# A change to a kernel

A Trainium2 kernel in raw Bass. Each change is traced through the code before it is run; then its result is given, and at the end why.

## The inputs

From the reference program:

~~~python
D_MODEL = 4096
BATCH = 1
SEQ = 256
DEPTH = 1
CHUNK = 64
WINDOW = 128
WIN_CHUNKS = WINDOW // CHUNK
ATTN_HEAD_DIM = 128
ATTN_Q_HEADS = D_MODEL // 256
ATTN_KV_HEADS = ATTN_Q_HEADS // 4
ATTN_WIDTH = ATTN_Q_HEADS * ATTN_HEAD_DIM
KV_WIDTH = ATTN_KV_HEADS * ATTN_HEAD_DIM
HGRN_HEADS = D_MODEL // 256
HGRN_EXPAND = 128
HGRN_HEAD_V = 128
HGRN_WIDTH = HGRN_HEADS * HGRN_EXPAND
HGRN_V_WIDTH = HGRN_HEADS * HGRN_HEAD_V
SPLITS = (ATTN_WIDTH, KV_WIDTH, KV_WIDTH, ATTN_WIDTH,
          HGRN_WIDTH, HGRN_WIDTH, HGRN_V_WIDTH, HGRN_V_WIDTH,
          D_MODEL, D_MODEL)
N_IN = int(sum(SPLITS))
SPLIT_POINTS = tuple(int(p) for p in np.cumsum(SPLITS)[:-1])
EPS = 1e-6
kernel_name = "hybrid_swa_sink_hgrn2_gated_merge"
_drawn_inputs = setup_inputs
def setup_inputs(seed: int = 0) -> dict:
    key = jax.random.key(seed)
    ks = jax.random.split(key, 10)
    f32 = jnp.float32
    x = jax.random.normal(ks[0], (BATCH, SEQ, D_MODEL), f32)
    norm_gain = 1.0 + 0.02 * jax.random.normal(ks[1], (DEPTH, D_MODEL), f32)
    w_in = jax.random.normal(ks[2], (DEPTH, D_MODEL, N_IN), f32) * D_MODEL ** -0.5
    attn_sinks = 0.5 * jax.random.normal(ks[3], (DEPTH, ATTN_Q_HEADS), f32)
    lb_logits = jax.random.normal(ks[4], (DEPTH + 1, HGRN_WIDTH), f32)
    hgrn_norm_gain = 1.0 + 0.02 * jax.random.normal(ks[5], (DEPTH, HGRN_V_WIDTH), f32)
    w_up_attn = jax.random.normal(ks[6], (DEPTH, ATTN_WIDTH, D_MODEL), f32) * ATTN_WIDTH ** -0.5
    w_up_hgrn = jax.random.normal(ks[7], (DEPTH, HGRN_V_WIDTH, D_MODEL), f32) * HGRN_V_WIDTH ** -0.5
    w_out = jax.random.normal(ks[8], (DEPTH, D_MODEL, D_MODEL), f32) * D_MODEL ** -0.5
    final_norm_gain = 1.0 + 0.02 * jax.random.normal(ks[9], (D_MODEL,), f32)
    return {"x": x, "norm_gain": norm_gain, "w_in": w_in, "attn_sinks": attn_sinks,
            "lb_logits": lb_logits, "hgrn_norm_gain": hgrn_norm_gain,
            "w_up_attn": w_up_attn, "w_up_hgrn": w_up_hgrn, "w_out": w_out,
            "final_norm_gain": final_norm_gain}
def setup_inputs(seed=0):
    import zlib
    import numpy as np
    out = dict(_drawn_inputs(seed))
    spreads = {}
    factors = {'norm_gain': 5.871, 'attn_sinks': 8.0, 'hgrn_norm_gain': 8.0, 'final_norm_gain': 2.81}
    for name, (base, spread) in spreads.items():
        noise = np.random.default_rng([zlib.crc32(name.encode()), seed]).standard_normal(out[name].shape)
        drawn = base * np.exp(spread * noise) if base else spread * noise
        out[name] = __import__('jax').numpy.asarray(drawn.astype(out[name].dtype))
    for name, factor in factors.items():
        out[name] = (out[name] * factor).astype(out[name].dtype)
    return out
~~~

## The kernel

This version passes the check below. Parts that the changes do not touch are left out, as marked.

~~~python
from contextlib import ExitStack
import concourse.bass as bass
from concourse import mybir
P = 128
F32 = mybir.dt.float32
F32R = mybir.dt.float32r
ALU = mybir.AluOpType
ACT = mybir.ActivationFunctionType
AX = mybir.AxisListType
AX_X = AX.X
SEQ = 256
TT = SEQ // P
D = 4096
KT = D // P
HD = 128
HEADS = 16
KVH = 4
GH = 4
GROUPS = HEADS // GH
CHUNK = 64
CHUNKS = SEQ // CHUNK
BLK = GH * HD
WID = HEADS * HD
UT = WID // P
NB = D // BLK
# ... lines 26 to 42 left out
T_AM = T_DIAG + P
T_SCAN = T_AM + P + SEEN
T_ID = T_SCAN + SEQ
# ... lines 46 to 51 left out
FINAL = [0, BLK] + [D - BLK - i * 2 * BLK for i in (2, 1, 0)] + [D]
# ... lines 53 to 56 left out
N_HG = GROUPS * 4 * KT
N_KV = N_HG + 2 * KT
N_AT = N_KV + GROUPS * 2 * KT
N_GATE = 2 * KT + 2 * UT
N_MERGE = N_AT + NB * N_GATE
LEVEL_ARGS = [22, 23, 24, 25, 26]
# ... lines 63 to 68 stand in the diff
Y_FROM = 4
HG_STAGE = 12
HG_COPY = 16
Y_AT = [0, 2] + [GH * (j - 1) for j in range(2, NB)]
def count(base, per=0, it=0):
    def c(k=0, unit=1):
        if isinstance(it, int):
            return (base + per * it + k) // unit
        assert per % unit == 0
        return it * (per // unit) + (base + k) // unit
    return c
def build(nc, x, norm_gain, w_in, attn_sinks, lb_logits, hgrn_norm_gain, w_up_attn, w_up_hgrn,
          w_out, final_norm_gain, tables, out):
    ctx = ExitStack()
    with ctx:
        def sb(name, shape, dt=F32):
            return ctx.enter_context(nc.sbuf_tensor(name, shape, dt))
        def sem(name):
            return ctx.enter_context(nc.semaphore(name))
        raw = sb("raw", [P, RING, 2, BLK])
        w_hi = sb("w_hi", [P, RING, BLK], F32R)
        w_lo = sb("w_lo", [P, RING, BLK], F32R)
        h_hi = sb("h_hi", [P, KT, SEQ], F32R)
        h_lo = sb("h_lo", [P, KT, SEQ], F32R)
        region_base = nc.sbuf_base
        sb("branch_region", [P, 4 * UT * SEQ])
        proj_base = nc.sbuf_base
        sb("proj_region", [P, NB * GH * SEQ])
        k_att = sb("k_att", [P, GH, SEQ])
        v_att = sb("v_att", [P, TT, BLK])
        tab = sb("tab", [P, T_ALL])
        vec = sb("vec", [P, 80])
        lb = sb("lb", [P, HEADS])
        oml = sb("oml", [P, HEADS])
        sink = sb("sink", [P, HEADS])
# ... lines 104 to 109 stand in the diff
            for s in shape[1:]:
                n *= s
            return nc.alloc_sbuf_tensor_at(name, shape, dt, offset=base), base + n
        a_hi, b1 = at(region_base, "a_hi", [P, UT, SEQ], F32R)
        a_lo, b2 = at(b1, "a_lo", [P, UT, SEQ], F32R)
        b_hi, b3 = at(b2, "b_hi", [P, UT, SEQ], F32R)
        b_lo, _ = at(b3, "b_lo", [P, UT, SEQ], F32R)
        decay, q = at(region_base, "decay", [P, L_X + 1, SEQ])
        lev_m, q = at(q, "lev_m", [P, NL + 1, P])
        at_m, q = at(q, "at_m", [P, TT, P])
        fg, q = at(q, "fg", [P, SEQ])
        kf, q = at(q, "kf", [P, SEQ])
        gl, q = at(q, "gl", [P, SEQ])
        qn, q = at(q, "qn", [P, TT, NEAR])
        cross, q = at(q, "cross", [P, P])
        osq, q = at(q, "osq", [P, TT, HD])
        msq, q = at(q, "msq", [P, 8])
        rs, q = at(q, "rs", [P, 8])
        bb, q = at(q, "bb", [P, TT, HD])
        turn_h, q = at(q, "turn_h", [P, TT, BLK])
        land_h, q = at(q, "land_h", [P, GH, SEQ])
        assert q <= b2
        x_in, q = at(region_base, "x_in", [P, TT, D])
        vrow, q = at(q, "vrow", [80, P])
        lbw, q = at(q, "lbw", [P, 80])
        xr, q = at(region_base, "xr", [P, TT, D])
        fgain, q = at(q, "fgain", [P, D])
        sq_o, q = at(q, "sq_o", [P, BLK])
        proj, _ = at(proj_base, "proj", [P, NB, GH * SEQ])
        sq_x, q = at(proj_base, "sq_x", [P, SQ])
        sq_v, q = at(q, "sq_v", [P, SQ])
        warm, q = at(q, "warm", [P, P])
        q = proj_base + 4 * 4 * GH * SEQ
# ... lines 143 to 157 stand in the diff
        lev = ctx.enter_context(nc.psum_tensor("lev", [P, 2 * 512], F32))
        mis = ctx.enter_context(nc.psum_tensor("mis", [P, 512], F32))
        outp = ctx.enter_context(nc.psum_tensor("outp", [P, 512], F32))
        w_landed = [sem(f"w_landed{i}") for i in range(RING)]
        hi_ready = sem("hi_ready")
        lo_ready = sem("lo_ready")
        pe_done = sem("pe_done")
        tile0_done = sem("tile0_done")
        ident_in, tab_in, vec_in, sink_in = sem("ident_in"), sem("tab_in"), sem("vec_in"), sem("sink_in")
        x_landed = [sem(f"x_landed{i}") for i in range(len(X_CUTS) - 1)]
        eps_set, warm_set = sem("eps_set"), sem("warm_set")
        xsq, xsq_v = sem("xsq"), sem("xsq_v")
        xs_sum, xs_root, xs_rs = sem("xs_sum"), sem("xs_root"), sem("xs_rs")
        x_tr, h_hi_done, h_lo_done = sem("x_tr"), sem("h_hi_done"), sem("h_lo_done")
        vec_tr, vec_ready = sem("vec_tr"), sem("vec_ready")
        lb_chain, lb_exp, lb_ready = sem("lb_chain"), sem("lb_exp"), sem("lb_ready")
        staged = sem("staged")
        f_turned, q_turned, k_turned, qa_turned = sem("f_turned"), sem("q_turned"), sem("k_turned"), sem("qa_turned")
        f_ready, q_ready, qa_ready = sem("f_ready"), sem("q_ready"), sem("qa_ready")
        silu_done, i_copied, v_copied = sem("silu_done"), sem("i_copied"), sem("v_copied")
        fg_done, kf_done, ln_done, g_done = sem("fg_done"), sem("kf_done"), sem("ln_done"), sem("g_done")
        dec_args, dec_done, dec_mul = sem("dec_args"), sem("dec_done"), sem("dec_mul")
        levels_done, cross_done, cross_copied = sem("levels_done"), sem("cross_done"), sem("cross_copied")
        ends_used, masked, att_done = sem("ends_used"), sem("masked"), sem("att_done")
        ho_done, osq_done, root_done, rs_done = sem("ho_done"), sem("osq_done"), sem("root_done"), sem("rs_done")
        bb_done, bb_tr, b_hi_done, b_lo_done = sem("bb_done"), sem("bb_tr"), sem("b_hi_done"), sem("b_lo_done")
# ... lines 184 to 190 stand in the diff
        xr_in = [sem("xr_in0"), sem("xr_in1")]
        res_done, rsq_done, gained = sem("res_done"), sem("rsq_done"), sem("gained")
        fs_sum, fs_root, fs_rs, stored = sem("fs_sum"), sem("fs_root"), sem("fs_rs"), sem("stored")
        fin_0, fin_1 = sem("fin_0"), sem("fin_1")
        ident = tab[:, T_ID:T_ID + P]
# ... lines 196 to 202 left out
        def level_scores(t, i):
# ... lines 204 to 206 left out
            elif i in INNER:
                o = lev[:, t * 512 + (i - 1) * half:t * 512 + i * half]
# ... lines 209 to 215 left out
        def near_scores(t):
            return lev[:, (t + 1) * 512 - NEAR:(t + 1) * 512]
        spots = [lev[:, 0:512], lev[:, 512:1024], mis[:, :], outp[:, :]]
        def heads(slot):
            return proj[:, bass.ds(slot, 1), :].rearrange("p one (h t) -> p (one h) t", h=GH)
        def flat(slot):
# ... lines 222 to 229 stand in the diff
        block = ctx.enter_context(nc.Block())
        @block.sync
        def _(sp):
            sp.dma_start(vrow[0:32, :], norm_gain.rearrange("a (c p) -> (a c) p", p=P)).then_inc(vec_in, 16)
            sp.dma_start(tab[:, T_ID:], tables[:, T_ID:]).then_inc(ident_in, 16)
# ... lines 235 to 237 left out
            def load_steps(n, w, col, steps, first=0):
                with sp.Fori(0, steps // (2 * RING)) as c:
                    for r in range(RING):
                        sp.wait_ge(lo_ready, c * (2 * RING) + n(2 * r - 2 * RING + 2))
                        sp.dma_start(raw[:, r, :, :], w[:, bass.ds(c * (2 * RING) + (first + 2 * r), 2), bass.ds(col, BLK)]
                                     ).then_inc(w_landed[r], 16)
            def load_first(w, col):
                for r in range(RING):
                    load_x(r)
                    sp.dma_start(raw[:, r, :, :], w[:, 2 * r:2 * r + 2, bass.ds(col, BLK)]).then_inc(w_landed[r], 16)
                sp.dma_start(tab[:, 0:T_ID], tables[:, 0:T_ID]).then_inc(tab_in, 16)
                with sp.Fori(1, KT // (2 * RING)) as c:
                    for r in range(RING):
                        sp.wait_ge(lo_ready, c * (2 * RING) + (2 * r - 2 * RING + 2))
                        sp.dma_start(raw[:, r, :, :], w[:, bass.ds(c * (2 * RING) + 2 * r, 2), bass.ds(col, BLK)]
# ... lines 253 to 256 left out
            with sp.Fori(1, GROUPS) as g:
                for b, c0 in enumerate((C_FB, C_QB, C_IB, C_ZB)):
                    load_steps(count(b * KT, 4 * KT, g), w_in_r, g * BLK + c0, KT)
# ... lines 260 to 291 left out
        def _(pe):
# ... lines 293 to 313 left out
            def hgrn_side(k, hd, slot, b, groups):
                if k == 8:
                    pe.wait_ge(dec_mul, hd(1))
                    nc.tensor.matmul(outp[:, SEQ:SEQ + P], decay[:, L_X, 0:P], decay[:, L_X, P:SEQ],
# ... lines 318 to 324 left out
                if k == 20:
# ... lines 326 to 328 left out
                    iv = rows(slot + 2)[:, :, b * HD:(b + 1) * HD]
                    nc.tensor.matmul(outp[:, 0:P], at_m[:, 0, :], iv[:, 0, :], start=True, stop=True)
                    nc.tensor.matmul(outp[:, P:SEQ], at_m[:, 1, :], iv[:, 1, :], start=True, stop=False)
                    m = nc.tensor.matmul(outp[:, P:SEQ], cross[:, :], iv[:, 0, :], start=False, stop=True)
                    m.then_inc(ho_done, 1)
                if k == 28:
                    pe.wait_ge(bb_done, hd(1))
                    for t in range(TT):
                        m = nc.tensor.transpose(mis[:, t * P:(t + 1) * P], bb[:, t, :], ident)
                    m.then_inc(bb_tr, 1)
            def attn_scores(k, hd, g):
                if k == 13:
                    pe.wait_ge(qw_done, hd(1))
# ... lines 342 to 348 stand in the diff
                    for i in range(3):
                        m = nc.tensor.transpose(mis[:, i * P:(i + 1) * P], s_sb[:, i * P:(i + 1) * P], ident)
                    m.then_inc(p_tr, 1)
                if k == 8:
                    pe.wait_ge(pt_copied, hd(1))
                    pe.wait_ge(v_copied, 1)
                    vh = v_att[:, :, bass.ds(g * HD, HD)]
# ... lines 356 to 365 stand in the diff
                    nc.tensor.matmul(mis[:, 0:P], warm[:, :], warm[:, :], start=True, stop=True)
            pe.wait_ge(warm_set, 1)
            keep_warm(WARM)
            pe.wait_ge(vec_in, 48)
            pe.wait_ge(ident_in, 16)
            nc.tensor.transpose(outp[:, 0:80], vrow[0:80, :], ident[0:80, 0:80]).then_inc(vec_tr, 1)
            def input_pair(p):
# ... lines 373 to 377 left out
                for i in range(2):
                    for t in range(TT):
                        kt = 2 * p + i
                        m = nc.tensor.transpose(spots[p % 4][:, (i * TT + t) * P:(i * TT + t + 1) * P],
                                                x_in[:, t, kt * P:(kt + 1) * P], ident)
                m.then_inc(x_tr, 1)
            def hgrn_group(n, g, hd, prev_slot, side):
                before = [(i_copied, g), (silu_done, g), (staged, g * 2 + 1), (staged, g * 2 + 2)]
                for b in range(4):
                    free = before[b] if side or b >= 2 else None
                    for k in range(KT):
                        kk = b * KT + k
                        if not side and b == 0 and k % 2 == 0:
                            pe.wait_ge(h_lo_done, k // 2 + 1)
                        step_r(n, kk, b % 2, h_hi, h_lo, k, k == KT - 1, free)
                        if side:
# ... lines 394 to 400 left out
            with hinted(pe, GROUPS) as g:
                hgrn_group(count(0, 4 * KT, g), g, count(-GH, GH, g), ((g + 1) % 2) * 4, True)
            last_set = ((GROUPS - 1) % 2) * 4
            n = count(N_HG)
            before = [(i_copied, GROUPS), (silu_done, GROUPS), (staged, 2 * GROUPS + 1), (v_copied, 1)]
            for b in range(4):
                for k in range(KT):
# ... lines 408 to 410 left out
                    hgrn_side(k, lambda i, b=b: (GROUPS - 1) * GH + b + i, last_set, b, GROUPS)
# ... lines 412 to 415 left out
            def attn_blocks(n, hd, g):
                before = [(staged, g + (2 * GROUPS + 2)), (silu_done, g + (GROUPS + 1))]
                for b in range(2):
                    for k in range(KT):
                        kk = b * KT + k
# ... lines 421 to 434 stand in the diff
                    pe.wait_ge(a_lo_done, HEADS)
                    pe.wait_ge(b_lo_done, HEADS)
                for k in range(UT):
                    step_r(n, 2 * KT + k, 0, a_hi, a_lo, k, k == UT - 1, (sig_a_done, j + 1))
# ... lines 439 to 441 left out
            with hinted(pe, NB) as j:
                merge(count(N_AT, N_GATE, j), j, False)
            def project(n, before, first):
                for b in range(2):
                    for k in range(KT):
                        if first and b == 0 and k % GH == 0:
                            pe.wait_ge(y_lo_done, k // GH + 1)
                        step_r(n, b * KT + k, b, h_hi, h_lo, k, k == KT - 1, before[b], tile0_done)
            project(count(N_MERGE), [(ya_done, NB), (yb_part, NB)], True)
            with hinted(pe, NB // 2) as m:
                project(count(N_MERGE, 2 * KT, m), [(res_done, m * 4 - 2), (res_done, m * 4)], False)
        @block.scalar
        def _(act):
            def round_step(n, k, fresh=False):
# ... lines 456 to 459 left out
                nc.scalar.activation(w_hi[:, k % RING, :], raw[:, (k // 2) % RING, k % 2, :], ACT.Copy).then_inc(hi_ready, 1)
            def scaled(rows_sb, par, func):
                for t in range(TT):
                    m = nc.scalar.activation(rows_sb[:, t, :], acc[:, par, t * BLK:(t + 1) * BLK], func, scale=small[:, 8 + t:9 + t])
# ... lines 464 to 467 left out
            def hgrn_epilogue(b, par, n_end, slot, g):
                if b == 2:
                    act.wait_ge(pe_done, n_end)
                    scaled(rows(slot + 2), par, ACT.Copy).then_inc(i_copied, 1)
# ... lines 472 to 479 left out
            def hgrn_copy(b, g, slot):
                act.wait_ge(f_turned if b == 0 else q_turned, g + 1)
                nc.scalar.activation(flat(slot + b), land_h[:, :, :].rearrange("p h t -> p (h t)"), ACT.Copy
# ... lines 483 to 491 left out
            def hgrn_side(k, hd, groups, slot, b):
                if k == 13:
                    act.wait_ge(cross_done, hd(1))
                    nc.scalar.activation(cross[:, :], outp[:, SEQ:SEQ + P], ACT.Copy).then_inc(cross_copied, 1)
                if k == 24:
                    act.wait_ge(ho_done, hd(1))
                    for t in range(TT):
                        m = nc.scalar.activation(osq[:, t, :], outp[:, t * P:(t + 1) * P], ACT.Square, scale=SCALE,
                                                 accum_out=msq[:, t:t + 1])
                    m.then_inc(osq_done, 1)
                    act.wait_ge(osq_done, hd(1))
                    nc.scalar.activation(rs[:, 0:TT], msq[:, 0:TT], ACT.Sqrt, bias=eps_t[:, :]).then_inc(root_done, 1)
                if k == 31:
# ... lines 505 to 511 stand in the diff
                    for t in range(TT):
                        nc.scalar.activation(s_sb[:, cuts[t]], s_sb[:, cuts[t]], ACT.Exp, bias=negm[:, t:t + 1],
                                             accum_out=rowsum[:, t:t + 1])
                    nc.scalar.activation(esink[:, 0:TT], negm[:, 0:TT], ACT.Exp, bias=sink[:, bass.ds(hd(0), 1)]).then_inc(p_exp, 1)
# ... lines 516 to 524 stand in the diff
                    nc.scalar.activation(qw[:, :], heads(qslot)[:, b, :], ACT.Copy, scale=SCALE).then_inc(qw_done, 1)
            act.dma_start(vrow[32:64, :], lb_logits.rearrange("a (c p) -> (a c) p", p=P)).then_inc(vec_in, 16)
            act.dma_start(vrow[64:80, :], hgrn_norm_gain.rearrange("a (c p) -> (a c) p", p=P)).then_inc(vec_in, 16)
            act.wait_ge(eps_set, 1)
            nc.scalar.activation(small[:, 0:1], eps_t[:, :], ACT.Sqrt)
# ... lines 530 to 536 left out
            def input_pair(p):
                act.wait_ge(x_tr, p + 1)
                for i in range(2):
                    kt = 2 * p + i
                    m = nc.scalar.activation(h_hi[:, kt, :], spots[p % 4][:, i * SEQ:(i + 1) * SEQ], ACT.Copy, scale=vec[:, kt:kt + 1])
# ... lines 542 to 545 left out
            def hgrn_group(n, hd, g, slot, prev_slot, side, first=False):
                for b in range(4):
                    for k in range(KT):
                        kk = b * KT + k
                        if first and b == 0 and k % 2 == 0 and k // 2 + 1 < KT // 2:
                            input_pair(k // 2 + 1)
                        if first and b == 0:
# ... lines 553 to 574 left out
                        if side:
                            hgrn_side(k, lambda i, b=b: hd(b + i), g, prev_slot, b)
                        if side or b == 3:
                            hgrn_ahead(k, lambda i, b=b: hd(b + 1 + i))
            hgrn_group(count(0), count(-GH, GH, 0), 0, 0, 4, False, first=True)
            with hinted(act, GROUPS) as g:
                hgrn_group(count(0, 4 * KT, g), count(-GH, GH, g), g, (g % 2) * 4, ((g + 1) % 2) * 4, True)
            last_set = ((GROUPS - 1) % 2) * 4
            n = count(N_HG)
            for b in range(4):
                for k in range(KT):
                    if b == 3 and k == 28:
                        act.wait_ge(qa_ready, 1)
                    round_step(n, b * KT + k)
                    if k == HG_STAGE:
                        if b == 0:
                            hgrn_epilogue(3, 1, n(0), last_set, GROUPS)
                        elif b == 1:
                            stage(turn_h, 0, n(KT), ACT.Copy)
                        elif b == 2:
                            act.wait_ge(pe_done, n(2 * KT))
                            scaled(v_att, 1, ACT.Copy).then_inc(v_copied, 1)
                        elif b == 3:
                            act.wait_ge(k_turned, 1)
                            stage(turn_h, 0, n(3 * KT), ACT.Copy)
                    hgrn_side(k, lambda i, b=b: (GROUPS - 1) * GH + b + i, GROUPS, last_set, b)
                    if b < 3:
# ... lines 602 to 608 stand in the diff
                    for k in range(KT):
# ... lines 610 to 615 stand in the diff
                            scaled(rows(((g + 1) % 2) * 2 + 1), 1, ACT.Silu).then_inc(silu_done, 1)
                        if k == 7 and b == 1:
                            stage(turn_a, 0, n(KT), ACT.Copy)
                        if k == QA_FROM + SUBS * SUBS and b == 1:
# ... lines 620 to 629 stand in the diff
            def merge(n, j, side):
# ... lines 631 to 636 stand in the diff
                    if side and k < 2 * KT:
                        h0 = (GROUPS - 1) * GH + k // 16
                        if k < 48:
                            attn_load(k % 16, GROUPS - 1, ((GROUPS - 1) % 2) * 2, k // 16 + 1)
# ... lines 641 to 647 stand in the diff
                    if k == 2 * KT + 3:
                        act.wait_ge(pe_done, n(2 * KT))
                        scaled(sig_b, 1, ACT.Sigmoid).then_inc(sig_b_done, 1)
            merge(count(N_AT), 0, True)
            with hinted(act, NB) as j:
                merge(count(N_AT, N_GATE, j), j, False)
            def project(n, first, a):
                for b in range(2):
                    for k in range(KT):
                        if first and b == 0 and k in Y_AT:
                            j = Y_AT.index(k)
                            act.wait_ge(y_ready, j + 1)
                            nc.scalar.activation(h_hi[:, j * GH:(j + 1) * GH, :], heads(j), ACT.Copy).then_inc(y_hi_done, 1)
                        round_step(n, b * KT + k)
                        if k == 6 and not (first and b == 0):
                            squares(a(b - 1))
            def squares(i):
                for t in range(TT):
                    act.wait_ge(res_done, i * 2 + (t + 1))
                    m = nc.scalar.activation(sq_o[:, :], xr[:, t, bass.ds(i * BLK, BLK)], ACT.Square,
                                             accum_out=ssq[:, t, bass.ds(i, 1)])
# ... lines 669 to 671 left out
            with hinted(act, NB // 2) as m:
                project(count(N_MERGE, 2 * KT, m), False, count(0, 2, m))
            nc.scalar.activation(small[:, 6:7], eps_t[:, :], ACT.Sqrt)
            squares(NB - 1)
# ... lines 676 to 678 left out
            act.wait_ge(gained, NB - 1)
            for i in range(len(FINAL) - 2):
                cols = slice(FINAL[i], FINAL[i + 1])
                nc.scalar.activation(xr[:, 1, cols], xr[:, 1, cols], ACT.Copy, scale=small[:, 5:6]).then_inc(fin_1, 1)
        @block.vector
        def _(dve):
            def rest_step(n, k):
                dve.wait_ge(hi_ready, n(k + 1))
                nc.vector.tensor_tensor(w_lo[:, k % RING, :], raw[:, (k // 2) % RING, k % 2, :],
                                        w_hi[:, k % RING, :].bitcast(F32), ALU.subtract).then_inc(lo_ready, 1)
            def turn_part(dst, rows_sb, i):
                a, q = i // SUBS, i % SUBS
                src = rows_sb[a * SUB:(a + 1) * SUB].rearrange("p t (h q r) -> p q t h r", h=GH, q=SUBS)[:, q]
                to = dst[q * SUB:(q + 1) * SUB].rearrange("p h (t a j) -> p a t h j", t=TT, a=SUBS)[:, a]
                return nc.vector.transpose(to, src)
# ... lines 694 to 698 left out
            def hgrn_ahead(k, hd, f_count, slot, b):
                if k == 18:
# ... lines 701 to 703 left out
                    nc.vector.tensor_scalar(fg[:, :], f, oml[:, bass.ds(hd(0), 1)], lb[:, bass.ds(hd(0), 1)], ALU.mult, ALU.add).then_inc(fg_done, 1)
# ... lines 705 to 709 left out
                if k in LEVEL_ARGS:
# ... lines 711 to 718 left out
                    last = nc.vector.tensor_tensor(dv[:, :, 1, :], gv[:, :, 1, :], mid, ALU.subtract)
                    if i == 4:
                        last.then_inc(dec_args, 1)
                if k == 28:
                    gv = g_view.rearrange("p (c t) -> p c t", t=CHUNK)
                    end = gv[:, :, CHUNK - 1:CHUNK].broadcast_to([P, CHUNKS, CHUNK])
                    nc.vector.tensor_tensor(decay[:, L_END, :].rearrange("p (c t) -> p c t", t=CHUNK), end, gv,
                                            ALU.subtract).then_inc(dec_args, 1)
            def hgrn_side(k, hd, z_count, slot, b):
                if k in range(1, 8):
# ... lines 729 to 731 left out
                    if k == 1:
                        dve.wait_ge(kf_done, hd(1))
                        dve.wait_ge(q_ready, z_count)
# ... lines 735 to 774 left out
                if k == 27:
                    dve.wait_ge(rs_done, hd(1))
                    dve.wait_ge(silu_done, z_count)
                    for t in range(TT):
                        m = nc.vector.scalar_tensor_tensor(bb[:, t, :], outp[:, t * P:(t + 1) * P], rs[:, t:t + 1],
                                                           rows(slot + 3)[:, t, b * HD:(b + 1) * HD], ALU.mult, ALU.mult)
                    m.then_inc(bb_done, 1)
                if k == 31:
                    dve.wait_ge(b_hi_done, hd(1))
# ... lines 784 to 790 stand in the diff
                    nc.vector.tensor_tensor(s_sb[:, cuts[0]], lev[:, 0:P], tab[:, T_AM:T_AM + P], ALU.add)
                    nc.vector.tensor_tensor(s_sb[:, cuts[1]], lev[:, P:P + SEEN], tab[:, T_AM + P:T_AM + P + SEEN], ALU.add
                                            ).then_inc(s_masked, 1)
                if k == 3:
                    dve.wait_ge(s_masked, hd(1))
                    nc.vector.reduce_max(mx[:, 0:1], s_sb[:, cuts[0]], AX_X)
                    nc.vector.reduce_max(mx[:, 1:2], s_sb[:, cuts[1]], AX_X).then_inc(mx_done, 1)
                    dve.wait_ge(mx_done, hd(1))
                    nc.vector.tensor_scalar(negm[:, 0:TT], mx[:, 0:TT], sink[:, bass.ds(hd(0), 1)], -1.0, ALU.max, ALU.mult
                                            ).then_inc(negm_done, 1)
                if k == 6:
                    dve.wait_ge(p_exp, hd(1))
                    nc.vector.tensor_tensor(den[:, 0:TT], rowsum[:, 0:TT], esink[:, 0:TT], ALU.add).then_inc(den_done, 1)
                    dve.wait_ge(den_done, hd(1))
                    nc.vector.reciprocal(rden[:, 0:TT], den[:, 0:TT]).then_inc(rden_done, 1)
                if k == 12:
                    dve.wait_ge(rden_done, hd(1))
# ... lines 808 to 817 stand in the diff
                                            ALU.subtract).then_inc(a_lo_done, 1)
            nc.vector.memset(warm[:, :], 0.0).then_inc(warm_set, 1)
            nc.vector.memset(eps_t[:, :], EPS).then_inc(eps_set, 1)
            dve.wait_ge(vec_tr, 1)
            nc.vector.tensor_copy(vec[:, :], outp[:, 0:80]).then_inc(vec_ready, 1)
# ... lines 823 to 829 left out
            def input_pair(p):
                dve.wait_ge(h_hi_done, p + 1)
                for i in range(2):
                    kt = 2 * p + i
                    m = nc.vector.scalar_tensor_tensor(h_lo[:, kt, :], spots[p % 4][:, i * SEQ:(i + 1) * SEQ], vec[:, kt:kt + 1],
                                                       h_hi[:, kt, :].bitcast(F32), ALU.mult, ALU.subtract)
# ... lines 836 to 840 left out
            def lower_bound(k):
                if k == 1:
# ... lines 843 to 848 left out
                    nc.vector.tensor_tensor(lbw[:, 16:32], l1, lbw[:, 32:48], ALU.subtract).then_inc(lb_chain, 1)
# ... lines 850 to 858 left out
            def hgrn_group(n, hd, g, slot, prev_slot, side):
                for b in range(4):
                    for k in range(KT):
# ... lines 862 to 890 left out
                        if b == 1 and k > HG_STAGE or b == 2 and k < HG_STAGE:
                            hgrn_turn(k, land_h, f_turned, HG_TURN if side else FIRST_TURN)
                        if b == 2 and k > HG_STAGE or b == 3 and k < HG_STAGE:
                            hgrn_turn(k, land_h, q_turned, HG_TURN if side else FIRST_TURN)
                        if side:
                            hgrn_side(k, lambda i, b=b: hd(b + i), g, prev_slot, b)
                        if b == 3:
                            hgrn_ahead(k, lambda i: hd(GH + i), g + 1, slot, 0)
                        elif side:
                            hgrn_ahead(k, lambda i, b=b: hd(b + 1 + i), g, prev_slot, b + 1)
            hgrn_group(count(0), count(-GH, GH, 0), 0, 0, 4, False)
            with hinted(dve, GROUPS) as g:
                hgrn_group(count(0, 4 * KT, g), count(-GH, GH, g), g, (g % 2) * 4, ((g + 1) % 2) * 4, True)
            last_set = ((GROUPS - 1) % 2) * 4
            n = count(N_HG)
            for b in range(4):
                for k in range(KT):
                    if k == HG_COPY + 1 and b == 1:
                        dve.wait_ge(staged, 2 * GROUPS + 1)
                    if k == min(QA_FIRST) and b == 3:
                        dve.wait_ge(staged, 2 * GROUPS + 2)
# ... lines 912 to 914 left out
                    if b == 3:
                        for i in QA_FIRST.get(k, []):
                            m = turn_part(heads(0), turn_h, i)
                            if i == SUBS * SUBS - 1:
                                m.then_inc(qa_ready, 1)
                    hgrn_side(k, lambda i, b=b: (GROUPS - 1) * GH + b + i, GROUPS, last_set, b)
# ... lines 921 to 927 stand in the diff
                    for k in range(KT):
                        kk = b * KT + k
# ... lines 930 to 949 stand in the diff
                        y_turn(k, y_turned)
                    if k == 2 * KT + UT + 3:
                        dve.wait_ge(pe_done, n(2 * KT + UT))
                        dve.wait_ge(sig_a_done, j + 1)
# ... lines 954 to 962 left out
            def y_turn(k, done):
                if Y_FROM <= k < Y_FROM + SUBS * SUBS:
                    m = turn_part(land, y_row, k - Y_FROM)
                    if k == Y_FROM + SUBS * SUBS - 1:
                        m.then_inc(done, 1)
            merge(count(N_AT), 0, True)
            with hinted(dve, NB) as j:
                merge(count(N_AT, N_GATE, j), j, False)
            def residual(i, par, n_end):
                cols = bass.ds(i * BLK, BLK)
                for t in range(TT):
# ... lines 974 to 977 left out
                    nc.vector.tensor_tensor(xr[:, t, cols], xr[:, t, cols], acc[:, par, t * BLK:(t + 1) * BLK], ALU.add
# ... lines 979 to 984 left out
            def project(n, first, a):
                for b in range(2):
                    for k in range(KT):
                        if first and b == 0 and k in Y_AT:
                            j = Y_AT.index(k)
                            dve.wait_ge(y_hi_done, j + 1)
                            nc.vector.tensor_tensor(h_lo[:, j * GH:(j + 1) * GH, :], heads(j),
                                                    h_hi[:, j * GH:(j + 1) * GH, :].bitcast(F32), ALU.subtract).then_inc(y_lo_done, 1)
                        if first and b == 0 and k == Y_FROM:
                            dve.wait_ge(y_done, NB)
# ... lines 995 to 1008 left out
            dve.wait_ge(xr_in[1], (NB // 2) * 32)
            residual(NB - 1, 1, N_MERGE + NB * KT)
            dve.wait_ge(rsq_done, 2 * NB)
# ... lines 1012 to 1014 left out
            dve.wait_ge(gained, NB - 1)
# ... lines 1016 to 1019 left out
            last = slice(D - BLK, D)
# ... lines 1021 to 1027 left out
def constant_tables(np):
# ... lines 1029 to 1035 left out
    for tile in range(TT):
        first = T_AM + tile * P
# ... lines 1038 to 1062 left out
~~~

## The check

Each version is built for the chip and then run in the instruction-level simulator with its race detector on. The run must end, and the outputs must be finite and agree with the reference within bounds. A version can fail by a data race, a semaphore race, a deadlock, NaN or inf, wrong values, a read of memory that it has not written, or a refusal by the build. The simulator fills memory that was never written with NaN and refuses most reads of bytes that still belong to an earlier tile.

## Change 1, to the kernel above

~~~diff
--- before.py
+++ after.py
@@ -63,6 +63,9 @@
 SUB = 32
 SUBS = P // SUB
 HG_TURN = {20: [0], 29: [1], 30: [2, 3], 0: [4], 8: [5, 6, 7], 9: [8, 9, 10], 10: [11, 12, 13], 11: [14, 15]}
+AA_TURN = {29: [0], 30: [1, 2], 31: [3, 4], 0: [5], 1: [6], 4: [7, 8], **{k: [k + 4] for k in range(5, 12)}}
+A_HI_AT = [17, 18, 19, 20]
+A_LO_AT = [20, 21, 24, 25]
 FIRST_TURN = {17: [0, 1], **{k: [k - 16] for k in range(18, KT)}}
 QA_FIRST = {14: [0], 16: [1], 18: [2, 3], 20: [4, 5], 21: [6, 7], 22: [8, 9], 23: [10, 11], 24: [12, 13], 25: [14, 15]}
 QA_FROM = 9
@@ -104,6 +107,12 @@
         ssq = sb("ssq", [P, TT, NB])
         small = sb("small", [P, 16])
         sums = sb("sums", [P, TT, SQ_N])
+        mx = sb("mx", [P, 8])
+        negm = sb("negm", [P, 8])
+        rowsum = sb("rowsum", [P, 8])
+        esink = sb("esink", [P, 8])
+        den = sb("den", [P, 8])
+        rden = sb("rden", [P, 8])
         eps_t = sb("eps_t", [P, 1])
         def at(base, name, shape, dt=F32):
             n = 4
@@ -143,15 +152,9 @@
         s_sb, q = at(q, "s_sb", [P, P + SEQ])
         p_t, q = at(q, "p_t", [P, 3, P])
         qw, q = at(q, "qw", [P, SEQ])
-        aa, q = at(q, "aa", [P, TT, HD])
-        mx, q = at(q, "mx", [P, 8])
-        negm, q = at(q, "negm", [P, 8])
-        rowsum, q = at(q, "rowsum", [P, 8])
-        esink, q = at(q, "esink", [P, 8])
-        den, q = at(q, "den", [P, 8])
-        rden, q = at(q, "rden", [P, 8])
+        aa, q = at(q, "aa", [P, TT, BLK])
         turn_a, q = at(q, "turn_a", [P, TT, BLK])
-        assert q <= proj_base + 4 * NB * GH * SEQ
+        assert q <= proj_base + 4 * (NB - 1) * GH * SEQ
         sig_b = k_att[:, :, :].rearrange("p h t -> p (h t)").rearrange("p (t n) -> p t n", t=TT)
         y_row = v_att
         acc = ctx.enter_context(nc.psum_tensor("acc", [P, 2, 2 * BLK], F32))
@@ -184,7 +187,7 @@
         qw_done, score_done, s_masked, mx_done, negm_done = sem("qw_done"), sem("score_done"), sem("s_masked"), sem("mx_done"), sem("negm_done")
         unseen_zero = sem("unseen_zero")
         p_exp, den_done, rden_done = sem("p_exp"), sem("den_done"), sem("rden_done")
-        p_tr, pt_copied, pv_done, aa_done, aa_tr, a_hi_done, a_lo_done = sem("p_tr"), sem("pt_copied"), sem("pv_done"), sem("aa_done"), sem("aa_tr"), sem("a_hi_done"), sem("a_lo_done")
+        p_tr, pt_copied, pv_done, aa_done, aa_turned, aa_tr, a_hi_done, a_lo_done = sem("p_tr"), sem("pt_copied"), sem("pv_done"), sem("aa_done"), sem("aa_turned"), sem("aa_tr"), sem("a_hi_done"), sem("a_lo_done")
         sig_a_done, sig_b_done, ya_done, yb_part, y_done = sem("sig_a_done"), sem("sig_b_done"), sem("ya_done"), sem("yb_part"), sem("y_done")
         y_turned, y_ready = sem("y_turned"), sem("y_ready")
         y_hi_done, y_lo_done = sem("y_hi_done"), sem("y_lo_done")
@@ -222,8 +225,8 @@
             return proj[:, bass.ds(slot, 1), :].rearrange("p one n -> p (one n)")
         def rows(slot):
             return proj[:, bass.ds(slot, 1), :].rearrange("p one (t n) -> p (one t) n", t=TT)
-        def hinted(engine, end):
-            return nc.Fori(1, end, engines=(engine.engine,), hint_back_edge=True)
+        def hinted(engine, end, first=1):
+            return nc.Fori(first, end, engines=(engine.engine,), hint_back_edge=True)
         land = heads(NB - 1)
         def x_piece(col):
             return next(i for i in range(len(X_CUTS) - 1) if X_CUTS[i] <= col < X_CUTS[i + 1])
@@ -342,7 +345,7 @@
                     keys = k_att[:, bass.ds(g, 1), :].rearrange("p one t -> p (one t)")
                     nc.tensor.matmul(lev[:, 0:P], qw[:, 0:P], keys[:, 0:P], start=True, stop=True)
                     nc.tensor.matmul(lev[:, P:P + SEEN], qw[:, P:SEQ], keys[:, SEQ - SEEN:], start=True, stop=True).then_inc(score_done, 1)
-            def attn_side(k, hd, g):
+            def attn_side(k, hd, g, u=None):
                 if k == 5:
                     pe.wait_ge(unseen_zero, 1)
                     pe.wait_ge(p_exp, hd(1))
@@ -356,10 +359,10 @@
                     nc.tensor.matmul(outp[:, 0:P], p_t[:, 0, :], vh[:, 0, :], start=True, stop=True)
                     nc.tensor.matmul(outp[:, P:SEQ], p_t[:, 1, :], vh[:, 0, :], start=True, stop=False)
                     nc.tensor.matmul(outp[:, P:SEQ], p_t[:, 2, :], vh[:, 1, :], start=False, stop=True).then_inc(pv_done, 1)
-                if k == 11:
+                if k == 11 and u is not None:
                     pe.wait_ge(aa_done, hd(1))
                     for t in range(TT):
-                        m = nc.tensor.transpose(lev[:, 512 + t * P:512 + (t + 1) * P], aa[:, t, :], ident)
+                        m = nc.tensor.transpose(lev[:, 512 + t * P:512 + (t + 1) * P], aa[:, t, u * HD:(u + 1) * HD], ident)
                     m.then_inc(aa_tr, 1)
             def keep_warm(times):
                 for _ in range(times):
@@ -421,14 +424,15 @@
                         step_r(n, kk, b % 2, h_hi, h_lo, k, k == KT - 1, before[b])
                         attn_side(k % 16, lambda i, u=kk // 16: hd(u + i), g)
                         attn_scores(k % 16, lambda i, u=kk // 16: hd(u + 1 + i), g if kk < 48 else g + 1)
-            with hinted(pe, GROUPS) as g:
+            attn_blocks(count(N_KV, 2 * KT, 1), count(-GH, GH, 1), 0)
+            with hinted(pe, GROUPS, 2) as g:
                 attn_blocks(count(N_KV, 2 * KT, g), count(-GH, GH, g), g - 1)
             def merge(n, j, side):
                 before = [(staged, 3 * GROUPS + 1), (silu_done, 2 * GROUPS)] if side else [(ya_done, j), (yb_part, j)]
                 for k in range(2 * KT):
                     step_r(n, k, k // KT, h_hi, h_lo, k % KT, k % KT == KT - 1, before[k // KT])
                     if side:
-                        attn_side(k % 16, lambda i, u=k // 16: (GROUPS - 1) * GH + u + i, GROUPS - 1)
+                        attn_side(k % 16, lambda i, u=k // 16: (GROUPS - 1) * GH + u + i, GROUPS - 1, k // 16)
                         if k < 48:
                             attn_scores(k % 16, lambda i, u=k // 16: (GROUPS - 1) * GH + u + 1 + i, GROUPS - 1)
                 if side:
@@ -505,7 +509,7 @@
                     act.wait_ge(bb_tr, hd(1))
                     nc.scalar.activation(b_hi[:, bass.ds(hd(0), 1), :].rearrange("p one t -> p (one t)"), mis[:, 0:SEQ], ACT.Copy,
                                          scale=vec[:, bass.ds(hd(64), 1)]).then_inc(b_hi_done, 1)
-            def attn_side(k, hd):
+            def attn_side(k, hd, u=None):
                 if k == 5:
                     act.wait_ge(negm_done, hd(1))
                     cuts = (slice(0, P), slice(P + SEQ - SEEN, P + SEQ))
@@ -516,9 +520,14 @@
                 if k == 9:
                     act.wait_ge(p_tr, hd(1))
                     nc.scalar.activation(p_t[:, :, :], mis[:, 0:3 * P].rearrange("p (i t) -> p i t", i=3), ACT.Copy).then_inc(pt_copied, 1)
-                if k == 15:
-                    act.wait_ge(aa_tr, hd(1))
+                if k == 15 and u is not None:
+                    act.wait_ge(aa_tr, u + 1)
                     nc.scalar.activation(a_hi[:, bass.ds(hd(0), 1), :].rearrange("p one t -> p (one t)"), lev[:, 512:512 + SEQ], ACT.Copy
+                                         ).then_inc(a_hi_done, 1)
+            def a_rounded(k, hd):
+                if k in A_HI_AT:
+                    u = A_HI_AT.index(k)
+                    nc.scalar.activation(a_hi[:, bass.ds(hd(u), 1), :].rearrange("p one t -> p (one t)"), land[:, u, :], ACT.Copy
                                          ).then_inc(a_hi_done, 1)
             def attn_load(k, g, qslot, b):
                 if k == 12:
@@ -602,7 +611,7 @@
                         hgrn_ahead(k, lambda i, b=b: (GROUPS - 1) * GH + b + 1 + i)
                     elif k >= 16:
                         attn_load(k % 16, 0, 0, 0)
-            with hinted(act, GROUPS) as g:
+            def attn_blocks(g, prior=None):
                 n = count(N_KV, 2 * KT, g)
                 hd = count(-GH, GH, g)
                 for b in range(2):
@@ -610,6 +619,8 @@
                         kk = b * KT + k
                         if k % 16 == 12:
                             act.wait_ge(qa_ready, g if kk < 48 else g + 1)
+                        if b == 0 and k == A_HI_AT[0] and prior is not None:
+                            act.wait_ge(aa_turned, g - 1)
                         round_step(n, kk)
                         if k == 7 and b == 0:
                             act.wait_ge(pe_done, n(0))
@@ -620,10 +631,15 @@
                             act.wait_ge(qa_turned, g)
                             nc.scalar.activation(flat((g % 2) * 2), flat(NB - 1), ACT.Copy).then_inc(qa_ready, 1)
                         attn_side(k % 16, lambda i, u=kk // 16: hd(u + i))
+                        if b == 0 and prior is not None:
+                            a_rounded(k, prior)
                         if kk < 48:
                             attn_load(k % 16, g - 1, ((g + 1) % 2) * 2, kk // 16 + 1)
                         else:
                             attn_load(k % 16, g, (g % 2) * 2, 0)
+            attn_blocks(1)
+            with hinted(act, GROUPS, 2) as g:
+                attn_blocks(g, count(-2 * GH, GH, g))
             def y_copy(j):
                 act.wait_ge(y_turned, j + 1)
                 nc.scalar.activation(flat(j), flat(NB - 1), ACT.Copy).then_inc(y_ready, 1)
@@ -631,6 +647,8 @@
                 for k in range(N_GATE):
                     if side and k == 12:
                         act.wait_ge(qa_ready, GROUPS)
+                    if side and k == A_HI_AT[0]:
+                        act.wait_ge(aa_turned, GROUPS - 1)
                     round_step(n, k)
                     if not side and k == Y_FROM + SUBS * SUBS + 1:
                         y_copy(j - 1)
@@ -641,7 +659,9 @@
                         if k == 7:
                             act.wait_ge(pe_done, n(0))
                             scaled(rows(((GROUPS - 1) % 2) * 2 + 1), 1, ACT.Silu).then_inc(silu_done, 1)
-                        attn_side(k % 16, lambda i: h0 + i)
+                        attn_side(k % 16, lambda i: h0 + i, k // 16)
+                    if side and k < KT:
+                        a_rounded(k, lambda i: (GROUPS - 2) * GH + i)
                     if k == KT + 8:
                         act.wait_ge(pe_done, n(KT))
                         scaled(rows(j), 0, ACT.Sigmoid).then_inc(sig_a_done, 1)
@@ -784,7 +804,18 @@
                     hi = b_hi[:, bass.ds(hd(0), 1), :].rearrange("p one t -> p (one t)").bitcast(F32)
                     nc.vector.scalar_tensor_tensor(b_lo[:, bass.ds(hd(0), 1), :].rearrange("p one t -> p (one t)"), mis[:, 0:SEQ],
                                                    vec[:, bass.ds(hd(64), 1)], hi, ALU.mult, ALU.subtract).then_inc(b_lo_done, 1)
-            def attn_side(k, hd, z_count, zslot, b):
+            def aa_turn(k):
+                for i in AA_TURN.get(k, []):
+                    m = turn_part(land, aa, i)
+                    if i == SUBS * SUBS - 1:
+                        m.then_inc(aa_turned, 1)
+            def a_rest(k, hd):
+                if k in A_LO_AT:
+                    u = A_LO_AT.index(k)
+                    hi = a_hi[:, bass.ds(hd(u), 1), :].rearrange("p one t -> p (one t)").bitcast(F32)
+                    nc.vector.tensor_tensor(a_lo[:, bass.ds(hd(u), 1), :].rearrange("p one t -> p (one t)"), land[:, u, :], hi,
+                                            ALU.subtract).then_inc(a_lo_done, 1)
+            def attn_side(k, hd, z_count, zslot, b, last=False):
                 cuts = (slice(0, P), slice(P + SEQ - SEEN, P + SEQ))
                 if k == 2:
                     dve.wait_ge(score_done, hd(1))
@@ -808,10 +839,10 @@
                     dve.wait_ge(pv_done, hd(1))
                     dve.wait_ge(silu_done, z_count)
                     for t in range(TT):
-                        m = nc.vector.scalar_tensor_tensor(aa[:, t, :], outp[:, t * P:(t + 1) * P], rden[:, t:t + 1],
+                        m = nc.vector.scalar_tensor_tensor(aa[:, t, b * HD:(b + 1) * HD], outp[:, t * P:(t + 1) * P], rden[:, t:t + 1],
                                                            rows(zslot)[:, t, b * HD:(b + 1) * HD], ALU.mult, ALU.mult)
                     m.then_inc(aa_done, 1)
-                if k == 15:
+                if k == 15 and last:
                     dve.wait_ge(a_hi_done, hd(1))
                     hi = a_hi[:, bass.ds(hd(0), 1), :].rearrange("p one t -> p (one t)").bitcast(F32)
                     nc.vector.tensor_tensor(a_lo[:, bass.ds(hd(0), 1), :].rearrange("p one t -> p (one t)"), lev[:, 512:512 + SEQ], hi,
@@ -921,7 +952,7 @@
                     if b < 3:
                         hgrn_ahead(k, lambda i, b=b: (GROUPS - 1) * GH + b + 1 + i, GROUPS, last_set, b + 1)
             nc.vector.memset(s_sb[:, P:P + SEQ - SEEN], 0.0).then_inc(unseen_zero, 1)
-            with hinted(dve, GROUPS) as g:
+            def attn_blocks(g, prior=None):
                 n = count(N_KV, 2 * KT, g)
                 hd = count(-GH, GH, g)
                 for b in range(2):
@@ -930,20 +961,38 @@
                         if b == 1 and k == QA_FROM:
                             dve.wait_ge(staged, g + (2 * GROUPS + 2))
                             dve.wait_ge(qa_ready, g)
+                        if b == 1 and k == min(k for k in AA_TURN if k > 16):
+                            dve.wait_ge(qa_ready, g + 1)
+                            dve.wait_ge(aa_done, hd(GH))
+                        if b == 0 and k == A_LO_AT[0] and prior is not None:
+                            dve.wait_ge(a_hi_done, prior(GH))
                         rest_step(n, kk)
+                        if b == 1 and k > 16 or b == 0 and k < 16 and prior is not None:
+                            aa_turn(k)
+                        if b == 0 and prior is not None:
+                            a_rest(k, prior)
                         attn_side(k % 16, lambda i, u=kk // 16: hd(u + i), g + GROUPS, ((g + 1) % 2) * 2 + 1, kk // 16)
                         if b == 1 and QA_FROM <= k < QA_FROM + SUBS * SUBS:
                             m = turn_part(land, turn_a, k - QA_FROM)
                             if k == QA_FROM + SUBS * SUBS - 1:
                                 m.then_inc(qa_turned, 1)
+            attn_blocks(1)
+            with hinted(dve, GROUPS, 2) as g:
+                attn_blocks(g, count(-2 * GH, GH, g))
             def merge(n, j, side):
                 for k in range(N_GATE):
                     if not side and k == Y_FROM:
                         dve.wait_ge(y_done, j)
+                    if side and k == A_LO_AT[0]:
+                        dve.wait_ge(a_hi_done, (GROUPS - 1) * GH)
                     rest_step(n, k)
+                    if side and k < 16:
+                        aa_turn(k)
+                    if side and k < KT:
+                        a_rest(k, lambda i: (GROUPS - 2) * GH + i)
                     if side and k < 2 * KT:
                         zs = ((GROUPS - 1) % 2) * 2 + 1
-                        attn_side(k % 16, lambda i: (GROUPS - 1) * GH + k // 16 + i, 2 * GROUPS, zs, k // 16)
+                        attn_side(k % 16, lambda i: (GROUPS - 1) * GH + k // 16 + i, 2 * GROUPS, zs, k // 16, last=True)
                     if k == 3 and not side:
                         add_b(j - 1, n(0))
                     if not side:
~~~

### Trace

1. Hunks in order.
 - `AA_TURN`, `A_HI_AT`, `A_LO_AT`: new schedule tables.
 - `mx`…`rden` become own SBUF tensors of 32 bytes each.
 - `aa` grows to `[P, TT, BLK]` in `proj`; the assert moves to `NB - 1` slots.
 - New semaphore `aa_turned`; `hinted` gains `first`.
 - PE: `attn_side` transposes `aa` only when `u` is given; trip g=1 is peeled.
 - ACT: `a_hi` comes from `lev` with `u`, else from `land` in `a_rounded`; waits on `aa_turned`.
 - DVE: `aa_turn` writes `land` from `aa`; `a_rest` writes `a_lo`; `aa` column block `b`; waits added.

2. Space. `land = heads(NB - 1)` is slot 7 of `proj`, each slot 4*1024 = 4096 bytes. The region starts at `proj_base + 4 * 4 * GH * SEQ`, slot 4. Slots 4 to 6 give 12288 bytes. `s_sb` 384*4 = 1536, `p_t` 1536, `qw` 1024, `aa` 2*512*4 = 4096, `turn_a` 4096: sum 12288. The assert needs q <= base + 4*7*1024, offset 28672 = 16384 + 12288, so equality holds if nothing stands between `q = ...` and `s_sb`. The diff context shows `s_sb` as line 143 directly after the `q` line 142. It closes exactly. The six new tensors add 192 bytes a partition; if each is padded to 32 bytes, nothing more. The total cannot be formed from the printed lines.

3. Numbers of `AA_TURN`. 29:[0], 30:[1,2], 31:[3,4], 0:[5], 1:[6], 4:[7,8], 5:[9], 6:[10], …, 11:[15]. All 16 pieces appear once, with `SUBS * SUBS - 1` = 15 last at k=11. `min(k for k in AA_TURN if k > 16)` is 29. In the comprehension `k` is local, so the loop's k survives.

4. Main loop on DVE, b=1, k=29 (kk=61). It waits `qa_ready >= g + 1` and `aa_done >= hd(GH)`. With hd = count(-GH, GH, g), hd(4) = 4g; at g=1 that is 4, the four heads of group 0. `aa_done` of u=3 is incremented at kk%16==12 of u=3, kk=60, which is b=1 k=28. The wait at k=29 follows it. `qa_ready` g+1 comes from ACT at b=1, k = QA_FROM+16 = 25: `flat(NB-1)` copied into `flat((g % 2) * 2)`. Initially `qa_ready` becomes 1 by DVE in the last HGRN pass. So ACT in trip g makes it g+1, and that copy's read of `land` is ordered before the first aa_turn write. ACT at k=25 does not depend on DVE k=29, only on `qa_turned` g, incremented on DVE at b=1 k=24. No cycle.

5. Can land be overwritten by the next writer before its readers finish? Next writer: `turn_part(land, turn_a)` at trip g+1, b=1 k=9. Readers of the aa contents: ACT `a_rounded` at b=0 k=17..20, DVE `a_rest` at b=0 k=20,21,24,25. DVE waits `a_hi_done >= prior(GH)` at k=20, ordering ACT's reads before later DVE writes; DVE's own reads precede in program order. In trip g+1 the DVE also waits `qa_ready, g` at k=9, previously needed. Closed.

6. Values of `prior`: count(-8, 4, g), prior(4) = 4g-4. In trip g=2: a_hi_done >= 4, with u = 0..3 at hd(u) = 0..3. Trip 3: prior(u) = 4..7, wait 8. Merge side: heads (GROUPS-2)*GH + u = 8..11, wait `(GROUPS - 1) * GH` = 12. But in merge side ACT also increments `a_hi_done` in attn_side for the last group, at k%16==15: k=15 with u=0, before k=17. Then `a_hi_done` may be met by different increments. Walk: ACT in merge: k=15 gives `a_hi_done` = 9 (head 12), then k=17..20 give 10..13. DVE at k=20 waits 12: that value is reached after head 12 plus u=0,1,2, so u=3 (ACT k=20) is not yet counted. DVE `a_rest` at k=20 reads `a_hi` u=0 (ACT k=17, value 10) , k=21 u=1 (11), k=24 u=2 (12), k=25 u=3 (13).

7. Does anything else order u=3? DVE at step k=25 executes `rest_step(n, k)`, waiting `hi_ready >= n(26)`. ACT's order at k: `round_step` (increments `hi_ready` to n(k+1)), `attn_side`, then `a_rounded`. So `hi_ready` of step 26 is issued by ACT at k=25, after `a_rounded` at k=20. In DVE `rest_step` at k=25 comes before `a_rest`. ACT is a strict FIFO per the PSUM page; the completion of an ACT instruction several places later, attached at the engine, implies the earlier has completed in order, though the skill's VectorE page says a read after write without wait on one engine can be stale. A race detector that counts semaphore increments on one engine in order would accept it: increments of `hi_ready` at k=25 follow the increment of `a_hi_done` at k=20.

8. The other DVE wait, k=15 `last`: `a_hi_done >= hd(1)` with hd(i)= 12 + k//16 + i. At k=15, it waits 13. ACT by then in k=15 has produced only 8 + 1 = 9: the four a_rounded of group 2 come at k=17..20. Check the prior count: trips 2 and 3 produced groups 0 and 1, so 8. Group 2 gives 4 more only from k=17. So DVE at k=15 waits for 13, reached only after ACT's `a_rounded` at k=20 of merge.

9. Can ACT reach k=20 while DVE stands at k=15? DVE at k=15 performs `rest_step` before `attn_side`, so `lo_ready` for step 15 is given. ACT at k=17 first waits `aa_turned >= GROUPS - 1` = 3: DVE gave it at k=11 in merge, before k=15. Then `round_step(n, 17..20)`. Its waits are left out (lines 456 to 459): it needs raw landed, and the `w_hi` slot `k % RING` free, which depends on PE steps finished k - RING. RING's value is left out (lines 53 to 56). PE step k needs `hi_ready` and `lo_ready` for k. With DVE stopped after step 15, PE finishes step 15, so ACT may round step k only while k - RING <= 15, that is, k = 20 requires RING >= 5. Raw ring: loads wait on `lo_ready >= 2r - 2*RING + 2`, raw holding 2*RING steps, so raw is no obstacle for 2*RING >= 5 or so.

10. Evidence for RING. `load_steps` runs `steps // (2 * RING)` trips with `KT` = 32 and UT = 16 likely; `merge` requires `per % unit`. RING divides 8 for whole trips over 16 steps: 1, 2, 4 or 8. The SBUF space: `raw` is RING*4096 bytes, `w_hi` and `w_lo` RING*2048 each: 8192 per slot. `h_hi` and `h_lo` take 32768 each, branch region 4*16*256*4 = 65536, proj 32768, `k_att` 4096, `v_att` 4096: 172032 bytes. `tab` adds several masks, P-multiples of 4 bytes. Usable is about 208 KiB = 212992. The remainder 40960 less `tab` (at least T_ID + P columns, several KiB) permits at most 4 slots (32768); RING = 8 needs 65536 and does not fit. So RING is 4, 2 or 1.

11. With RING = 4, ACT's write of `w_hi[:, 20 % 4]` needs PE step 16 done with slot 0 (step 16 used it). PE step 16 needs `lo_ready` for step 16, which DVE issues only at k=16 after passing k=15. ACT reaches at most k=19: `round_step(19)` needs step 15 done. At k=19 ACT has a_hi_done = 8 + 1 + 3 = 12, below 13. At k=20 `round_step` stands before `a_rounded`, so u=3 is not produced. DVE waits 13 for ever.

12. Recheck ACT k=15: it waits `aa_tr >= u + 1` = 1, met by PE k=11 with `aa_done >= 13`, DVE k=12. PE k=11 issues after step 11 and holds until DVE k=12, which the ring of 4 permits. So 9 is right. Does the old count of `a_hi_done` in the peeled trip add four more? Trip 1 passes `prior=None` and `u=None`, so no increments: total at merge start is 8, certain.

13. Could `round_step` skip the slot wait? Rounding step 20 into slot 0 while step 16's weights still await `rest_step(16)`, which reads `w_hi[:, 0]`, would overwrite them; passing code must wait on something derived from DVE or PE step 16. Either way the wait depends on DVE's step 16. The exact lines are left out, yet the data reuse forces it.

14. Forecast: the layout, turn schedule and loop values hold. The fault met first is in the side merge: DVE at k=15 waits for `a_hi_done` 13 while ACT can reach only 12 before it needs DVE's step 16. On a ring of 4, 2 or 1 this is certain on every schedule, so the run should hang; the weaker count of 12 at k=20 would come later. The remaining doubt is RING, whose line is left out.

Verdict before the run: it deadlocks (chance of passing: 7 in 100).

### Result

The version failed with a data race.

~~~text
RaceCondition: Single-core race (core 0)
WRITE(aa_80) without proper synchronization with prior op READ(aa_80) which is DVE instruction #1864, but this WRITE is only synchronized with DVE instructions through #1863.
Prior Instruction I-15892 : DVE StreamTranspose out=[dt.float32@proj_73_set+7264:[[8192, 32], [128, 2], [256, 4], [1, 32]]] in=[dt.float32@aa_80_set+98304:[[1024, 32], [128, 8], [1, 32]]] 
Current Instruction I-15917 : DVE TensorScalarPtr out=[dt.float32@aa_80_set:[[1024, 128], [1, 128]]] in=[dt.float32@outp_set:[[512, 128], [1, 128]], dt.float32@rden_set:[[8, 128], [1, 1]], dt.float32@proj_73_set:R[DVE_tmp_15930][[8192, 128], [1, 128]]] op0=AluOpType.mult reverse0=False op1=AluOpType.mult reverse1=False apply_transpose=False is_tensor_scalar_addr=False is_scalar_tensor_tensor=True is_tensor_tensor_scan=False negate_second_output=False 
~~~

## Trying a fix

The message: transpose #1864 reads `aa` from partition 96 (98304 / 1024), quarter 0, hence piece 12, run at `k` = 8; the later write of block 0 is at `k` = 12, ordered only through #1863. The `k` = 12 `hi_ready` wait likely leads back, over a ring of four, only to `rest_step` 8, just before piece 12. Pieces 12 to 15 are unordered. Growing `aa` to four blocks and adding `aa_turn` set this off. A repair needs a wait on `aa_turned` before the first new write, in the loop and in the side merge; waiting there keeps the schedule. Step 8's 13 is also wrong: ACT's order is head 12, then heads 8 to 11, so `k` = 15 needs 9 and `k` = 20 needs 13.

~~~diff
--- before.py
+++ after.py
@@ -844,5 +844,5 @@
                     m.then_inc(aa_done, 1)
                 if k == 15 and last:
-                    dve.wait_ge(a_hi_done, hd(1))
+                    dve.wait_ge(a_hi_done, hd(1) - (GH if b == 0 else 0))
                     hi = a_hi[:, bass.ds(hd(0), 1), :].rearrange("p one t -> p (one t)").bitcast(F32)
                     nc.vector.tensor_tensor(a_lo[:, bass.ds(hd(0), 1), :].rearrange("p one t -> p (one t)"), lev[:, 512:512 + SEQ], hi,
@@ -965,4 +965,6 @@
                             dve.wait_ge(qa_ready, g + 1)
                             dve.wait_ge(aa_done, hd(GH))
+                        if b == 0 and k == 12 and prior is not None:
+                            dve.wait_ge(aa_turned, g - 1)
                         if b == 0 and k == A_LO_AT[0] and prior is not None:
                             dve.wait_ge(a_hi_done, prior(GH))
@@ -984,6 +986,8 @@
                     if not side and k == Y_FROM:
                         dve.wait_ge(y_done, j)
+                    if side and k == 12:
+                        dve.wait_ge(aa_turned, GROUPS - 1)
                     if side and k == A_LO_AT[0]:
-                        dve.wait_ge(a_hi_done, (GROUPS - 1) * GH)
+                        dve.wait_ge(a_hi_done, (GROUPS - 1) * GH + 1)
                     rest_step(n, k)
                     if side and k < 16:
~~~

Piece 15 raises `aa_turned` at `k` = 11, so the wait at `k` = 12 covers all sixteen reads and cannot block on later work: 1 and 2 in the loop, 3 in the merge. The merge waits become 9, 13, 14, 15 and 16, each reached by ACT without needing DVE to move past its wait. The main risk is another unordered reuse of `land`, or one in the left-out lines, that the first race hid. Chance of passing: 84 in 100.

The patched version passed the check.

The run confirms that the three hunks together pass; it was not run on a chip. No hunk was tested alone, so the deadlock is not proven by a run. The ring of four rests on left-out lines. The waits on `aa_turned` remove the reported race. "`k` = 20 needs 13" is too strong: step 7 shows `hi_ready` ordering the last head. The wait could also stand in `attn_side`.

## Why change 1 failed

The rule that decides the case, that program order on DVE alone does not order a later write after an earlier read in this check, comes from the message. None of `rden_done`, `pv_done` and `silu_done` follows pieces 12 to 15 of the turn. Before the change PE read `aa`, and the DVE wait on `a_hi_done` behind `aa_tr` protected the next write. The Trainium skill's VectorE page measures a same-engine read after write going stale; harm on a chip in this direction is unsettled.

The trace in hindsight. Step 5 asked whether `land` could be overwritten before its readers finished, and the trace never asked it of `aa`. Step 14 then declared "turn schedule and loop values hold" and put the fault met first in the side merge. The pieces were counted rightly, but their order against the next write of `aa` was not secured, and the race in the loop body came first.

Order between two DVE instructions was assumed, as in step 5's "DVE's own reads precede in program order", which this check does not accept as an argument by itself. Listing the three waits at the write of `aa`, and the `hi_ready` wait of `rest_step` in front of them, would have shown the gap.

The deadlock of steps 8 to 11 is a sound recount (13 wanted, 12 reachable for a ring of 4). It lies in the side merge, after the loop trips where the checker stopped, so it was not run. The patched version removes it by making the wait at `k` = 15 ask for 9.

To carry over. When a buffer's reader stands on the engine that rewrites it, or is moved there, list the waits and explicit drains in front of the next write and check that one of them follows the last read, directly or through other waits. In this check, program order on DVE does not stand in for such a wait or drain.
